# A change to a kernel

A Trainium2 kernel in raw Bass. Each change is traced through the code before it is run; then its result is given, and at the end why.

## The inputs

From the reference program:

~~~python
D_MODEL = 1024
BATCH = 1
SEQ = 1024
DEPTH = 2
GRID_W = 64
HEAD_DIM = 64
BLOCK = 128
A_HEADS = 8
A_KV = 2
B_HEADS = 8
B_KV = 2
WINDOW = 128
C_HEADS = 16
NA_ROWS = 8
NA_COLS = 16
MEM_LEN = 256
M_HEADS = 4
M_HEAD_DIM = 128
MEM_W = M_HEADS * M_HEAD_DIM
REL_BUCKETS = 32
REL_MAX_DIST = 128
ROPE_THETA = 10000.0
EPS = 1e-6
MIX_EVEN = A_HEADS * HEAD_DIM + B_HEADS * HEAD_DIM + MEM_W
MIX_ODD = C_HEADS * HEAD_DIM + MEM_W
SPLIT_EVEN = [A_HEADS * HEAD_DIM, A_KV * HEAD_DIM, A_KV * HEAD_DIM,
              B_HEADS * HEAD_DIM, B_KV * HEAD_DIM, B_KV * HEAD_DIM,
              MEM_W, MIX_EVEN]
SPLIT_ODD = [C_HEADS * HEAD_DIM, C_HEADS * HEAD_DIM, C_HEADS * HEAD_DIM,
             MEM_W, MIX_ODD]
IN_EVEN = sum(SPLIT_EVEN)
IN_ODD = sum(SPLIT_ODD)
N_EVEN = (DEPTH + 1) // 2
N_ODD = DEPTH // 2
DEPTH_2 = 1
N_MIXERS = 4
POOL_WINDOWS = (2, 4, 8, 16)
POOL_GROUP = D_MODEL // len(POOL_WINDOWS)
S5_GROUP = 16
S5_GROUPS = D_MODEL // S5_GROUP
S5_STATE = 64
def setup_inputs(seed=0):
    out = dict(first_inputs(seed))
    for name, value in second_inputs(seed + 1).items():
        if name != "x":
            out[name + "_2"] = value
    return out
def setup_inputs(seed=0):
    import zlib
    import numpy as np
    out = dict(_drawn_inputs(seed))
    spreads = {}
    factors = {'norm_gain': 5.195,
     'mem_norm_gain': 8.0,
     'q_norm_a': 8.0,
     'k_norm_a': 8.0,
     'sink_b': 8.0,
     'rel_bias': 3.097,
     'norm_mix_g_2': 4.008,
     'norm_ffn_g_2': 4.763,
     'pool_b_2': 6.988,
     'ffn_conv_b_2': 8.0}
    for name, (base, spread) in spreads.items():
        noise = np.random.default_rng([zlib.crc32(name.encode()), seed]).standard_normal(out[name].shape)
        drawn = base * np.exp(spread * noise) if base else spread * noise
        out[name] = __import__('jax').numpy.asarray(drawn.astype(out[name].dtype))
    for name, factor in factors.items():
        out[name] = (out[name] * factor).astype(out[name].dtype)
    return out
~~~

## The kernel

This version passes the check below. Parts that the changes do not touch are left out, as marked.

~~~python
# ... lines 1 to 5 stand in the diff
F = mybir.dt.float32
R = mybir.dt.float32r
ALU = mybir.AluOpType
ACT = mybir.ActivationFunctionType
AX = mybir.AxisListType
S = 1024
DM = 1024
MEM = 256
EPS = 1e-6
NEG = -1e30
HID = 2816
HT_TILES = HID // 128
RPITCH = 64
# ... lines 19 to 22 left out
class Engine:
    def __init__(self, name, sem):
        self.name, self.sem, self.count, self.queue, self.seen = name, sem, 0, [], {}
    def wait(self, *tokens):
        for t in tokens:
# ... lines 28 to 33 left out
            if self.seen.get(id(sem), 0) < value:
                self.seen[id(sem)] = value
                self.queue.append(lambda e, s=sem, v=value: e.wait_ge(s, v))
    def do(self, fn, *tokens):
        self.wait(*tokens)
        self.count += 1
        self.queue.append(lambda e, f=fn, s=self.sem: f(e).then_inc(s, 1))
        return (self.sem, self.count)
# ... lines 42 to 47 left out
def dma(eng, dsem, out, in_, *tokens):
    eng.wait(*tokens)
    dsem.count += 16
    eng.queue.append(lambda e: e.dma_start(out, in_).then_inc(dsem.sem, 16))
    return (dsem.sem, dsem.count)
def build(nc, d):
    ctx = ExitStack()
    with ctx:
        def sb(name, shape, dt=F):
            return ctx.enter_context(nc.sbuf_tensor(name, shape, dt))
        def sem(name):
# ... lines 59 to 71 stand in the diff
        EO = sb("EO", [128, 3072])
        ID = sb("ID", [128, 128])
        ON = sb("ON", [128, 1])
        MH = sb("MH", [128, 1])
        COL = sb("COL", [128, NCOL])
        CM = sb("CM", [128, 64])
        ST = sb("ST", [128, 8, 4])
        RD = sb("RD", [128, 2, 2, 2])
        SK = sb("SK", [128, 8])
# ... lines 81 to 85 left out
        PS = ctx.enter_context(nc.psum_tensor("PS", [128, 8, 512], F))
        B_S, B_PT, B_O, B_X = 2, 4, 6, 7
        GQ = EO[:, 2944:3072].rearrange("p (a f) -> p a f", a=2)
        def q_at(slot, part, a=0, b=S):
            o = slot * 2048 + part * 1024
            return QKV[:, o + a:o + b]
        def k_at(slot, x, part, a=0, b=S):
# ... lines 93 to 99 left out
        PE, ACTE, DVE, POOL, SP = (Engine(n, sem("s_" + n)) for n in ("pe", "act", "dve", "pool", "sp"))
# ... lines 101 to 107 left out
        def last(engine):
            return (engine.sem, engine.count)
# ... lines 110 to 115 left out
        dma(SP, d_const, SK[:, :], bass.AP(d["sink"].tensor, 0, [[0, 128], [1, 8]]))
# ... lines 117 to 121 left out
        bank_free = [[] for _ in range(8)]
        free = {}
        toks = {}
# ... lines 125 to 128 left out
        def add_units(us):
            first, tiles = len(subs), []
# ... lines 131 to 160 left out
        def w_cols(src, k0, kn, cols):
            n = sum(c[1] for c in cols)
            def pieces(slot):
                v = WR[:, slot, 0:kn * n].rearrange("p (k n) -> p k n", n=n)
                at, out = 0, []
# ... lines 166 to 171 left out
        def w_rows(src, tiles, c0):
            def pieces(slot):
                out = []
                for k, runs in enumerate(tiles):
                    at = 0
# ... lines 177 to 181 left out
        def products(first, tiles, n, nh, out, rhs, rtok, out_free):
            k0, t, total = 0, None, sum(tiles)
            for j, m in enumerate(tiles):
                if n == nh - 1:
                    ahead(first + j)
                elif j == 0:
                    ahead(first)
                w = (first + j) % NSPL
                sides = [rhs(k0 + k) for k in range(m)]
                def mms(e, k0=k0, w=w, sides=sides):
                    for k, (rh, rl) in enumerate(sides):
                        wh, wl = WS[:, w, 0, 128 * k:128 * k + 128], WS[:, w, 1, 128 * k:128 * k + 128]
                        e.matmul(out, wh, rh, start=k0 + k == 0, stop=False)
                        e.matmul(out, wh, rl, start=False, stop=False)
                        x = e.matmul(out, wl, rh, start=False, stop=k0 + k == total - 1)
                    return x
                t = PE.do(mms, spl_tok[first + j], out_free if j == 0 else None, [rtok(k0 + k) for k in range(m)])
# ... lines 199 to 205 stand in the diff
            nt = n // 128
            for c in range(8):
                sl = c % 2
                sq = ACTE.do(lambda e, c=c, sl=sl: e.activation(P[:, sl, 0:n], src(c), ACT.Square), t_in[c], free.get(f"P{sl}"))
                def sums(e, c=c, sl=sl):
                    for t in range(nt):
                        m = e.matmul(PS[:, B_X, t:t + 1], P[:, sl, 128 * t:128 * t + 128], ON[:, :],
# ... lines 213 to 228 left out
        def norm_split(src, n, t_r, bank, col, dst, t_dst, t_in, ring):
# ... lines 230 to 232 left out
            for h in range(n // w):
                row = []
                for c in range(8):
# ... lines 236 to 246 left out
                    free[k] = [hi, lo]
                    row.append([hi, lo])
                bank_free[bank + h] = [t]
# ... lines 250 to 256 stand in the diff
                    deferred.remove(g)
        def pump():
            if cursor["gen"] is None:
                if cursor["task"] >= len(tasks):
                    if deferred:
# ... lines 262 to 273 stand in the diff
            while name not in done:
                assert pump(), name
            while deferred:
                step_deferred()
# ... lines 278 to 298 stand in the diff
            if scale == 1.0:
                return DVE.do(lambda e: e.tensor_tensor(lo, src, f32(hi), ALU.subtract), t, *waits)
            return DVE.do(lambda e: e.scalar_tensor_tensor(out=lo, in0=src, scalar=scale, in1=f32(hi),
                                                           op0=ALU.mult, op1=ALU.subtract), t, *waits)
        def hi_lo(src, hi, lo, scale, t, *waits):
            th = hi_of(hi, src, scale, t, *waits)
            return [th, lo_of(lo, src, hi, scale, th, *waits)]
        HALF = (slice(0, 64), slice(64, 128))
        def put_q(ps, slot, a, b, scale, t, *waits):
            out = []
            for x in (0, 1):
                dst = q_at(slot, x, a, b)
                me, other = HALF[x], HALF[1 - x]
                th = hi_of(dst[me, :], ps[me, :], scale, t, *waits)
                out += [th, lo_of(dst[other, :], ps[me, :], dst[me, :], scale, th, *waits)]
# ... lines 314 to 325 left out
        def evac_q(key, slot, scale):
            def evac(n, ps, t):
                r = put_q(ps, slot, 512 * n, 512 * n + 512, scale, t, free.get(f"Q{slot}"))
                bank_free[n] = r
                toks.setdefault(key, []).extend(r)
            return evac
        def evac_qm(key, slot, scale):
            def evac(n, ps, t):
                a, b = 512 * n, 512 * n + 512
                r = hi_lo(ps, q_at(slot, 0, a, b), q_at(slot, 1, a, b), scale, t, free.get(f"Q{slot}"))
                bank_free[n] = r
                toks.setdefault(key, []).extend(r)
            return evac
        def evac_k(key, slot):
            def evac(n, ps, t):
                r = put_k(ps, slot, 512 * n, 512 * n + 512, t, free.get(f"KV{slot}"))
                bank_free[n] = r
                toks.setdefault(key, []).extend(r)
            return evac
        def turn(e, src):
            for i in range(4):
                m = e.transpose(PS[:, B_X, 128 * i:128 * i + 128], src[:, 128 * i:128 * i + 128], ID[:, :])
            return m
        def evac_v(key, slot):
            v = v_at(slot).rearrange("p (t h x c) -> p t h x c", t=8, h=2, x=2)
            def evac(n, ps, t):
                c = ACTE.do(lambda e: e.activation(F1[:, :], ps, ACT.Copy), t, free.get("F1"))
                bank_free[n] = [c]
                yield
                tt = PE.do(lambda e: turn(e, F1), c, bank_free[B_X], t_c)
                free["F1"] = [tt]
                src = PS[:, B_X, :].rearrange("p (t h c) -> p t h c", t=4, h=2)
                r = hi_lo(src, v[:, 4 * n:4 * n + 4, :, 0, :], v[:, 4 * n:4 * n + 4, :, 1, :], 1.0, tt, free.get(f"KV{slot}"))
                bank_free[B_X] = r
                toks.setdefault(key, []).extend(r)
            return evac
        def evac_gate(key):
            def evac(n, ps, t):
                sl = SG[:, 512 * n:512 * n + 512]
# ... lines 365 to 371 stand in the diff
                sl = slice(512 * n, 512 * n + 512)
                x = DVE.do(lambda e: e.tensor_tensor(X[:, oc, sl], X[:, oc, sl], ps, ALU.add), t, toks["x"][oc])
                bank_free[n] = [x]
                toks["x"][oc] = [x]
            return evac
        COS = EO[:, 0:512].rearrange("p (t f) -> p t f", t=8)
        SIN = EO[:, 512:1024].rearrange("p (t f) -> p t f", t=8)
        def evac_rope(key, gi, put):
            def evac(n, ps, t):
# ... lines 381 to 406 left out
                x4 = DVE.do(lambda e: e.tensor_tensor(A, A, B, ALU.add), x3_)
                free["RB"] = [x4]
                yield
                t2 = PE.do(lambda e: turn(e, A), x4, bank_free[B_X])
                free["RA"] = [t2]
                r = put(PS[:, B_X, :], 512 * n, 512 * n + 512, t2)
# ... lines 413 to 424 stand in the diff
                banks = [B_S, B_S + 1] if nk > 512 else [B_S + t % 2]
                cut = nk // 2 if nk > 512 else nk
                def f(e):
                    for i, b in enumerate(banks):
                        o = PS[:, b, 0:cut]
                        a0 = kt0 * 128 + i * cut
                        qt = slice(128 * t, 128 * t + 128)
                        if mem:
                            m0 = 256 * mem_head(chunk)
                            qh, ql = q_at(q_slot, 0)[:, qt], q_at(q_slot, 1)[:, qt]
                            kh, kl = k_at(kv_slot, 0, 0)[:, m0:m0 + 256], k_at(kv_slot, 0, 1)[:, m0:m0 + 256]
                            e.matmul(o, qh, kh, start=True, stop=False)
                            e.matmul(o, qh, kl, start=False, stop=False)
                            m = e.matmul(o, ql, kh, start=False, stop=True)
                        else:
                            q = q_at(q_slot, h)[:, qt]
                            e.matmul(o, q, k_at(kv_slot, h, 0, a0, a0 + cut), start=True, stop=False)
# ... lines 442 to 467 stand in the diff
                    free[b_key] = [m0]
                    if sink is not None:
                        mx = DVE.do(lambda e: e.tensor_scalar(st[:, 1:2], st[:, 0:1], SK[:, sink[h]:sink[h] + 1], -1.0,
# ... lines 471 to 484 stand in the diff
                blocks = [(k, (0, 1)) for k in both] + [(k, (0,)) for k in span[0] if k not in both] + [(k, (1,)) for k in span[1] if k not in both]
                banks, used = [[]], 0
                for k, who in blocks:
                    if used + 128 * len(who) > 512:
                        banks.append([])
                        used = 0
# ... lines 491 to 497 stand in the diff
                def f(e):
# ... lines 499 to 505 stand in the diff
                bank_free[B_PT + pb] = r
                return pb, r, tt
            def values(h, blocks, pb, r, first, final):
                def f(e):
                    for i, (k, who, at) in enumerate(blocks):
                        n = 128 * len(who)
                        o = PS[:, B_O, 256 * h + 128 * who[0]:256 * h + 128 * who[0] + n]
                        hi, lo = PT[:, pb, 0, at:at + n], PT[:, pb, 1, at:at + n]
                        a, z = first and i == 0, final and i == len(blocks) - 1
                        if mem:
                            vv = v_at(kv_slot)[:, 512 * mem_head(chunk) + 256 * k:512 * mem_head(chunk) + 256 * k + 256]
                            e.matmul(o, vv[:, 0:128], hi, start=a, stop=False)
                            e.matmul(o, vv[:, 0:128], lo, start=False, stop=False)
                            m = e.matmul(o, vv[:, 128:256], hi, start=False, stop=z)
                        else:
                            vv = v_at(kv_slot)[:, 256 * k + 128 * h:256 * k + 128 * h + 128]
                            e.matmul(o, vv, hi, start=a, stop=False)
                            m = e.matmul(o, vv, lo, start=False, stop=z)
                    return m
                t = PE.do(f, r, tv, bank_free[B_O] if first else None)
# ... lines 526 to 532 stand in the diff
                    for x in (0, 1):
                        for h in range(nh):
                            w = 128 // nh
                            m = e.matmul(PS[w * h:w * h + w, B_X, 128 * x:128 * x + 128],
                                         RD[:, pp % 2, x, h:h + 1].to_broadcast([128, w]), ID[:, :], start=True, stop=True)
                    return m
                tr = PE.do(spread, recips, bank_free[B_X], t_c)
# ... lines 540 to 546 stand in the diff
                    bank_free[B_O] = [y]
                else:
                    c = [ACTE.do(lambda e, x=x: e.activation(YB[HALF[x], :], PS[HALF[1 - x], B_O, 256 * x:256 * x + 256], ACT.Copy),
                                 t_o, free.get("YB")) for x in (0, 1)]
                    s = [DVE.do(lambda e, x=x: e.tensor_tensor(YB[HALF[x], :], YB[HALF[x], :], PS[HALF[x], B_O, 256 * x:256 * x + 256],
                                                               ALU.add), c) for x in (0, 1)]
# ... lines 553 to 555 left out
                toks[f"y{chunk}"] = [y]
                if pp % 2 == 1:
                    n = pp // 2
                    def store():
# ... lines 560 to 623 stand in the diff
            return QKV[:, 2048 * part + 256 * c:2048 * part + 256 * c + 256]
        toks["x"] = [[t] for t in t_x]
        def ht(part, c):
            return HT[:, part, c, :]
        def ht_rhs(k, a, b):
# ... lines 629 to 638 left out
        for layer in (0, 1):
# ... lines 640 to 647 left out
            for h in range(4):
                def ev(n, ps, t, h=h, layer=layer):
# ... lines 650 to 652 left out
                    def tr(e):
# ... lines 654 to 686 left out
        def rtok(n, k):
            return toks["rhs"][n][k]
# ... lines 689 to 693 left out
        def window_bias():
            ob = EO[0:33, 2048:2560]
            t1 = dma(SP, d_vec, ob, d["onehot"], free["EO"])
            for h in range(8):
                k = f"VB{h % 2}"
                vb = YS[:, h % 2, :]
# ... lines 700 to 705 left out
            for i in range(3):
                free[f"YS{i}"] = [free["VB0"], free["VB1"]]
            return [free["VB0"], free["VB1"]]
        t_vec = window_bias()
        def in_units(w, cols):
            return [w_cols(w, 0, 4, cols), w_cols(w, 4, 4, cols)]
        def pairs_of(base, j):
# ... lines 713 to 738 stand in the diff
                hi = ACTE.do(lambda e, sl=sl: e.activation(y_dst(11, 0)[:, sl], SG[:, sl], ACT.Copy), toks["y11"], free["KV1"])
                lo = DVE.do(lambda e, sl=sl: e.tensor_tensor(y_dst(11, 1)[:, sl], SG[:, sl], f32(y_dst(11, 0)[:, sl]), ALU.subtract),
                            hi, free["KV1"])
                free[f"SG{n}"] = [hi, lo]
                rr.append([hi, lo])
# ... lines 744 to 746 left out
            for oc in range(8):
                us = [w_rows(w_out, [last_rows[8 + k] for k in range(4)], 128 * oc)]
# ... lines 749 to 755 left out
        def reload_tasks(layer):
            toks["yp"] = {}
            def gen():
                ring = 0
                t_ht = last(PE)
                for c in range(11):
                    wait = t_ht if c < 8 else (free["Q0"] if c == 8 else free["KV1"])
                    rr = []
                    for n in range(2):
                        sl = slice(512 * n, 512 * n + 512)
# ... lines 766 to 768 left out
                        ld = dma(SP, d_ys[i], YS[:, i, :], d["yd"][c, :, sl], toks[f"yd{c}{n}"], free.get(f"YS{i}"))
                        hi = ACTE.do(lambda e, i=i, c=c, sl=sl: e.activation(y_dst(c, 0)[:, sl], YS[:, i, :], ACT.Copy), ld, wait)
                        lo = (POOL, DVE)[n].do(lambda e, i=i, c=c, sl=sl: e.tensor_tensor(y_dst(c, 1)[:, sl], YS[:, i, :], f32(y_dst(c, 0)[:, sl]),
                                                                                          ALU.subtract), hi, ld, wait)
                        free[f"YS{i}"] = [hi, lo]
                        rr.append([hi, lo])
# ... lines 775 to 781 stand in the diff
            order = [("m", j) for j in range(4)] + [("a", j) for j in range(4)] + [("b", j) for j in range(4)]
            def q_task(i):
                kind, j = order[i]
                key, slot = f"q0{i}", i % 2
                if kind == "m":
                    proj(key, in_units(w, [(1536 + 128 * j, 128)]), evac_qm(key, slot, sm), ht_rhs, rtok)
# ... lines 788 to 794 left out
                else:
                    if j == 0:
                        proj("kb", in_units(w, [(1280, 128)]), evac_k("kb", 0), ht_rhs, rtok)
                        proj("vb", in_units(w, [(1408, 128)]), evac_v("vb", 0), ht_rhs, rtok)
                    proj(key, in_units(w, pairs_of(768, j)), evac_q(key, slot, s8), ht_rhs, rtok)
            def rows(i):
                kind, j = order[(i + 0)]
                return {"m": [(1024 + 128 * j, 128)], "a": pairs_of(0, j), "b": pairs_of(512, j)}[kind]
            def att_of(i, g):
# ... lines 804 to 812 stand in the diff
                o = (2048, 1024)[j % 2]
                bt = EO[:, o:o + 768].rearrange("p (h n) -> p h n", h=2)
                for x in (0, 1):
                    src = bass.AP(d["bvec"].tensor, (j + 4 * x) * 65536 + 127, [[511, 128], [1, 384]])
                    tb = dma(SP, d_bias, bt[:, x, :], src, t_vec, free["RA"], free["RB"], free.get(f"BT{j % 2}"))
                def bias(t, h):
# ... lines 819 to 826 stand in the diff
            order = [("m", j) for j in range(4)] + [("c", j) for j in range(8)]
            def q_task(i):
                kind, j = order[i]
                key, slot = f"q1{i}", i % 2
                if kind == "m":
                    proj(key, in_units(w, [(3072 + 128 * j, 128)]), evac_qm(key, slot, sm), ht_rhs, rtok)
                else:
                    kv = (j + 1) % 2
                    proj(f"kc{j}", in_units(w, [(1024 + 128 * j, 128)]), evac_k(f"kc{j}", kv), ht_rhs, rtok)
                    proj(f"vc{j}", in_units(w, [(2048 + 128 * j, 128)]), evac_v(f"vc{j}", kv), ht_rhs, rtok)
                    proj(key, in_units(w, [(128 * j, 128)]), evac_q(key, slot, s8), ht_rhs, rtok)
            def rows(i):
                kind, j = order[i]
                return [(1024 + 128 * j, 128)] if kind == "m" else [(128 * j, 128)]
            def att_of(i, g):
# ... lines 842 to 848 stand in the diff
                    head = 2 * j + x
                    for half in (0, 1):
                        off = head * 64 * 960 + (1 - half) * RPITCH + 15
                        tb = dma(SP, d_bias, ed[HALF[half], :], bass.AP(d["rpb"].tensor, off, [[959, 64], [1, 896]]),
                                 free["EO"], free.get(f"CB{x}"))
                    edge.append(ed)
                    inner.append(inn)
                for x in (0, 1):
# ... lines 857 to 859 left out
                    DVE.do(lambda e, x=x: e.memset(inner[x][0:64, 512:640], NEG), t2)
                    DVE.do(lambda e, x=x: e.memset(inner[x][64:128, 0:64], NEG), t2)
                    ready.append(DVE.do(lambda e, x=x: e.memset(inner[x][64:128, 576:640], NEG), t2))
                def bias(t, h):
                    if 2 <= t <= 5:
                        return inner[h], ready[h], f"CB{h}"
# ... lines 866 to 873 stand in the diff
            for i in range(4):
                free[f"NT{i}"] = [free["BIAS"], free["RA"], free["RB"], free["EO"]]
            toks["rhs"] = norm_split(xs, S, r, B_S, col, ht, free["HT"], toks["x"], HRING)
# ... lines 877 to 894 left out
        bank_free[B_S] = bank_free[B_S + 1] = [t]
        pool_first, _ = add_units([w_cols(d["pool_w"][g], 0, 2, [(0, 256)]) for g in range(4)])
# ... lines 897 to 922 left out
        bank_free[B_S] = bank_free[B_S + 1] = [h]
# ... lines 924 to 955 left out
        plan = []
        for g0, g1 in groups:
# ... lines 958 to 961 left out
            for oc in range(8):
                c0 = [(128 * oc, 128)]
                us = [w_cols(d["ffn_out"], g0, 4, c0), w_cols(d["ffn_out"], g0 + 4, g1 - g0 - 4, c0)]
# ... lines 965 to 971 left out
        for i, (kind, j, base, g0, g1, first, tiles) in enumerate(plan):
# ... lines 973 to 987 left out
            if kind == "in":
# ... lines 989 to 992 left out
                c2 = ACTE.do(lambda e, T=T, ps=ps, w=w, col=col: e.activation(T, ps, ACT.Identity, bias=COL[:, C_CB + col:C_CB + col + 1],
                                                                              scale=w[2]), t, buf_free[bi])
                c1 = DVE.do(lambda e, T=T, ps=ps, w=w: e.scalar_tensor_tensor(out=T[:, 1:S], in0=ps[:, 0:S - 1], scalar=w[1], in1=T[:, 1:S],
                                                                             op0=ALU.mult, op1=ALU.add), c2)
                c0 = DVE.do(lambda e, T=T, ps=ps, w=w: e.scalar_tensor_tensor(out=T[:, 2:S], in0=ps[:, 0:S - 2], scalar=w[0], in1=T[:, 2:S],
# ... lines 998 to 1018 left out
        SP.wait(t_out, t_vec, (d_y[0].sem, d_y[0].count), (d_y[1].sem, d_y[1].count), (d_mkv.sem, d_mkv.count))
        block = ctx.enter_context(nc.Block())
        @block.sync
        def _(e):
            SP.run(e)
        @block.scalar
        def _(e):
            ACTE.run(e)
        @block.vector
        def _(e):
            DVE.run(e)
        @block.gpsimd
        def _(e):
            POOL.run(e)
        @block.tensor
        def _(e):
            PE.run(e)
def shape_constants():
    f = np.float32
    tok = np.arange(S)
# ... lines 1039 to 1058 left out
def kernel(**inputs):
# ... lines 1060 to 1070 left out
    arrays = dict(
        xT=a["x"][0].T, memT=a["mem"][0].T, cols=cols, qn=a["q_norm_a"][0], kn=a["k_norm_a"][0],
        sink=a["sink_b"][0], relb=a["rel_bias"], rpb=np.repeat(padded.reshape(16, 1, 15 * RPITCH), 64, axis=1),
        w_in_even=a["w_in_even"][0], w_in_odd=a["w_in_odd"][0], w_out_even=a["w_out_even"][0],
        w_out_odd=a["w_out_odd"][0], w_mem=a["w_mem_kv"], pool_w=a["pool_w_2"][0], ffn_in=a["ffn_w_in_2"][0],
# ... lines 1076 to 1089 left out
~~~

## The check

Each version is built for the chip and then run in the instruction-level simulator with its race detector on. The run must end, and the outputs must be finite and agree with the reference within bounds. A version can fail by a data race, a semaphore race, a deadlock, NaN or inf, wrong values, a read of memory that it has not written, or a refusal by the build. The simulator fills memory that was never written with NaN and refuses most reads of bytes that still belong to an earlier tile.

## Change 1, to the kernel above

~~~diff
--- before.py
+++ after.py
@@ -1,5 +1,6 @@
 import math
 from contextlib import ExitStack
+from types import SimpleNamespace
 import numpy as np
 import concourse.bass as bass
 from concourse import mybir
@@ -59,13 +60,14 @@
             return ctx.enter_context(nc.semaphore(name))
         HT = sb("HT", [128, 2, 8, S], R)
         X = sb("X", [128, 8, S])
-        YS = sb("YS", [128, 3, 512])
         YB = sb("YB", [128, 256])
         NRAW, NSPL = 3, 6
         WR = sb("WR", [128, NRAW, 512])
         WS = sb("WS", [128, NSPL, 2, 256], R)
         QKV = sb("QKV", [128, 16384], R)
-        P = sb("P", [128, 2, 1024])
+        PY = sb("PY", [128, 3584])
+        P = PY[:, 0:2048].rearrange("p (a n) -> p a n", a=2)
+        YS = PY[:, 2048:3584].rearrange("p (a n) -> p a n", a=3)
         PT = sb("PT", [128, 2, 2, 512], R)
         F1 = sb("F1", [128, 512])
         SG = sb("SG", [128, S])
@@ -199,7 +201,7 @@
                 if n == nh - 1:
                     spl_free[w] = [t]
                 k0 += m
-                if j % 2 == 1 and j < len(tiles) - 1:
+                if j < len(tiles) - 1:
                     yield
             return t
         def norm_stats(src, n, t_in, stat, bank, between=lambda: None):
@@ -250,7 +252,7 @@
                 out.append(row)
             return out
         tasks, done, deferred = [], {}, []
-        cursor = {"task": 0, "gen": None}
+        cursor = {"task": 0, "gen": None, "at": 0}
         def step_deferred():
             for g in list(deferred):
                 if next(g, "end") == "end":
@@ -262,12 +264,12 @@
                         step_deferred()
                         return True
                     return False
-                cursor["gen"] = tasks[cursor["task"]][1]()
+                cursor["gen"], cursor["at"] = tasks[cursor["task"]][1](), 0
+            cursor["at"] += 1
             if next(cursor["gen"], "end") == "end":
                 done[tasks[cursor["task"]][0]] = True
                 cursor["task"] += 1
-                cursor["gen"] = None
-                return pump()
+                cursor["gen"], cursor["at"] = None, 0
             step_deferred()
             return True
         def require(name):
@@ -278,21 +280,33 @@
         def run_dense():
             while pump():
                 pass
-        def proj(name, us, evac, rhs, rtok, width=S):
+        def run_upto(n):
+            while cursor["task"] < n:
+                pump()
+            while deferred:
+                step_deferred()
+        def proj(name, us, evac, rhs, rtok, width=S, apart=False):
             first, tiles = add_units(us)
+            w = min(width, 512)
+            nh = width // w
+            def half(n):
+                t = yield from products(first, tiles, n, nh, PS[:, n, 0:w], lambda k: rhs(k, n * w, n * w + w),
+                                        lambda k: rtok(n, k), bank_free[n])
+                toks["rhs_done"] = [t]
+                g = evac(n, PS[:, n, 0:w], t)
+                if g is not None:
+                    next(g, None)
+                    deferred.append(g)
             def gen():
-                w = min(width, 512)
-                nh = width // w
                 for n in range(nh):
-                    t = yield from products(first, tiles, n, nh, PS[:, n, 0:w], lambda k: rhs(k, n * w, n * w + w),
-                                            lambda k: rtok(n, k), bank_free[n])
-                    toks["rhs_done"] = [t]
-                    g = evac(n, PS[:, n, 0:w], t)
-                    if g is not None:
-                        next(g, None)
-                        deferred.append(g)
-                    yield
-            tasks.append((name, gen))
+                    yield from half(n)
+                    if n < nh - 1:
+                        yield
+            if apart:
+                for n in range(nh):
+                    tasks.append((f"{name}:{n}", lambda n=n: half(n), len(tiles)))
+            else:
+                tasks.append((name, gen, nh * len(tiles)))
         def hi_of(hi, src, scale, t, *waits):
             return ACTE.do(lambda e: e.activation(hi, src, ACT.Copy, scale=scale), t, *waits)
         def lo_of(lo, src, hi, scale, t, *waits):
@@ -365,7 +379,7 @@
                 th = ACTE.do(lambda e: e.activation(sl, ps, ACT.Tanh, scale=0.5), t, free.get(f"SG{n}"))
                 r = DVE.do(lambda e: e.scalar_tensor_tensor(out=sl, in0=sl, scalar=1.0, in1=ps, op0=ALU.add, op1=ALU.mult), th)
                 bank_free[n] = [r]
-                toks.setdefault(key, []).append(r)
+                toks[f"{key}:{n}"] = [r]
             return evac
         def evac_x(oc):
             def evac(n, ps, t):
@@ -413,12 +427,12 @@
                 bank_free[B_X] = r
                 toks.setdefault(key, []).extend(r)
             return evac
-        counter = {"pt": 0, "st": 0}
+        counter = {"pt": 0, "st": 0, "p": 0}
         late = []
         def flush_late():
             while late:
                 late.pop(0)()
-        def attention(chunk, gate_key, q_slot, kv_slot, heads, keys, wants, bias=None, sink=None, mem=False, q_scale_rows=None):
+        def attention(chunk, gate_key, q_slot, kv_slot, heads, keys, wants, slots, bias=None, sink=None, mem=False, wide=False):
             tq, tk, tv = (toks[x] for x in wants)
             def qk(t, h):
                 kt0, nk = keys(t)
@@ -442,26 +456,24 @@
                             m = e.matmul(o, q, k_at(kv_slot, h, 1, a0, a0 + cut), start=False, stop=True)
                     return m
                 return PE.do(f, tq, tk, *[bank_free[b] for b in banks]), banks, nk, cut
-            def soft(t, h, pp, scores):
+            n_slots, slot_cols = slots
+            def maxima(t, h, scores):
                 tok, banks, nk, cut = scores
-                sl = t % 2
+                sl = counter["p"] % n_slots
+                counter["p"] += 1
                 st = ST[:, counter["st"] % 8, :]
                 counter["st"] += 1
-                pf = free.get(f"P{sl}")
-                den = st[:, 2:3]
+                p = PY[:, slot_cols * sl:slot_cols * sl + nk]
                 def two(ap):
                     return ap.rearrange("p (b n) -> p b n", n=cut)
                 s_in = PS[:, banks[0]:banks[0] + len(banks), 0:cut]
-                p_out = P[:, sl, 0:nk]
                 if bias is None:
                     mx = DVE.do(lambda e: e.tensor_reduce(st[:, 1:2], s_in, AX.XY, ALU.max, negate=True), tok)
-                    ex = ACTE.do(lambda e: e.activation(two(p_out), s_in, ACT.Exp, bias=st[:, 1:2], accum_out=den), mx, pf)
-                    for b in banks:
-                        bank_free[b] = [ex]
                 else:
                     b_ap, b_tok, b_key = bias(t, h)
-                    m0 = DVE.do(lambda e: e.tensor_tensor_reduce(out=two(p_out), in0=s_in, in1=two(b_ap), scale=1.0, scalar=NEG,
-                                                                 op0=ALU.add, op1=ALU.max, accum_out=st[:, 0:1]), tok, pf, b_tok)
+                    m0 = DVE.do(lambda e: e.tensor_tensor_reduce(out=two(p), in0=s_in, in1=two(b_ap), scale=1.0, scalar=NEG,
+                                                                 op0=ALU.add, op1=ALU.max, accum_out=st[:, 0:1]),
+                                tok, free.get(f"W{sl}"), b_tok)
                     for b in banks:
                         bank_free[b] = [m0]
                     free["BIAS"] = [m0]
@@ -471,14 +483,27 @@
                                                               ALU.max, ALU.mult), m0, t_c)
                     else:
                         mx = DVE.do(lambda e: e.tensor_scalar(st[:, 1:2], st[:, 0:1], -1.0, None, ALU.mult), m0)
-                    ex = ACTE.do(lambda e: e.activation(p_out, p_out, ACT.Exp, bias=st[:, 1:2], accum_out=den), mx)
-                rd = RD[:, pp % 2, sl, h:h + 1]
+                return mx, sl, st, p, (s_in, two, banks)
+            def exps(t, h, pp, got):
+                mx, sl, st, p, (s_in, two, banks) = got
+                den = st[:, 2:3]
+                if bias is None:
+                    ex = ACTE.do(lambda e: e.activation(two(p), s_in, ACT.Exp, bias=st[:, 1:2], accum_out=den), mx, free.get(f"W{sl}"))
+                    for b in banks:
+                        bank_free[b] = [ex]
+                else:
+                    ex = ACTE.do(lambda e: e.activation(p, p, ACT.Exp, bias=st[:, 1:2], accum_out=den), mx)
+                rd = RD[:, pp % 2, t % 2, h:h + 1]
                 dn = ex
                 if sink is not None:
                     es = ACTE.do(lambda e: e.activation(st[:, 3:4], SK[:, sink[h]:sink[h] + 1], ACT.Exp, bias=st[:, 1:2]), mx)
-                    dn = DVE.do(lambda e: e.tensor_tensor(den, den, st[:, 3:4], ALU.add), ex, es)
-                rc = DVE.do(lambda e: e.reciprocal(rd, den), dn, free.get(f"RD{pp % 2}"))
-                return ex, rc
+                    dn = [ex, es]
+                def recip():
+                    if sink is None:
+                        return DVE.do(lambda e: e.reciprocal(rd, den), dn, free.get(f"RD{pp % 2}"))
+                    d2 = DVE.do(lambda e: e.tensor_tensor(den, den, st[:, 3:4], ALU.add), dn)
+                    return DVE.do(lambda e: e.reciprocal(rd, den), d2, free.get(f"RD{pp % 2}"))
+                return ex, recip, sl
             def plan(pp):
                 span = [range(keys(t)[0], keys(t)[0] + keys(t)[1] // 128) for t in (2 * pp, 2 * pp + 1)]
                 both = [k for k in span[0] if k in span[1]]
@@ -491,7 +516,7 @@
                     banks[-1].append((k, who, used))
                     used += 128 * len(who)
                 return span, banks
-            def turn_weights(pp, h, ex, span, blocks):
+            def turn_weights(ex, span, blocks, slots):
                 pb = counter["pt"] % 2
                 counter["pt"] += 1
                 n = sum(128 * len(b[1]) for b in blocks)
@@ -499,7 +524,7 @@
                     for k, who, at in blocks:
                         for i, x in enumerate(who):
                             c = 128 * (k - span[x][0])
-                            m = e.transpose(PS[:, B_PT + pb, at + 128 * i:at + 128 * i + 128], P[:, x, c:c + 128], ID[:, :])
+                            m = e.transpose(PS[:, B_PT + pb, at + 128 * i:at + 128 * i + 128], PY[:, slot_cols * slots[x] + c:slot_cols * slots[x] + c + 128], ID[:, :])
                     return m
                 tt = PE.do(f, ex, bank_free[B_PT + pb], t_c)
                 r = hi_lo(PS[:, B_PT + pb, 0:n], PT[:, pb, 0, 0:n], PT[:, pb, 1, 0:n], 1.0, tt, free.get(f"PT{pb}"))
@@ -526,7 +551,7 @@
                 free[f"PT{pb}"] = [t]
                 return t
             def finish(pp, t_o, recips):
-                require(gate_key)
+                require(f"{gate_key}:{pp // 2}")
                 a = 256 * pp
                 nh = len(heads)
                 def spread(e):
@@ -540,7 +565,7 @@
                 free[f"RD{pp % 2}"] = [tr]
                 sg = SG[:, a:a + 256]
                 g = DVE.do(lambda e: e.scalar_tensor_tensor(out=sg, in0=PS[:, B_X, 0:256], scalar=0.5, in1=sg, op0=ALU.mult, op1=ALU.mult),
-                           tr, toks[gate_key])
+                           tr, toks[f"{gate_key}:{pp // 2}"])
                 bank_free[B_X] = [g]
                 if mem:
                     y = DVE.do(lambda e: e.tensor_tensor(sg, PS[:, B_O, 0:256], sg, ALU.mult), g, t_o)
@@ -560,64 +585,88 @@
                         w = dma(SP, d_y[n], d["yd"][chunk, :, 512 * n:512 * n + 512], SG[:, 512 * n:512 * n + 512], y)
                         free[f"SG{n}"] = [w]
                         toks[f"yd{chunk}{n}"] = [w]
-                    if chunk == 11:
-                        free[f"SG{n}"] = [y]
-                    else:
-                        free[f"SG{n}"] = [y]
+                    free[f"SG{n}"] = [y]
+                    if chunk != 11:
                         late.append(store)
-            pend = None
-            recips = {}
+            def release(t_o):
+                free[f"KV{kv_slot}"] = [t_o]
+            return SimpleNamespace(heads=heads, wide=wide, q_slot=q_slot, qk=qk, maxima=maxima, exps=exps, plan=plan, turn=turn_weights,
+                                   values=values, finish=finish, release=release, recips={}, slots=slots)
+        pend = {"job": None, "slots": None}
+        def finish_job(job, from_bank=0):
+            for i in range(from_bank, len(job.banks)):
+                job.t_o = job.a.values(job.h, job.banks[i], *job.got[i][:2], i == 0, i == len(job.banks) - 1)
+            if job.h == len(job.a.heads) - 1:
+                if job.pp == 3:
+                    job.a.release(job.t_o)
+                return True
+            return False
+        def turn_job(job, i):
+            job.got.append(job.a.turn(job.ex, job.span, job.banks[i], job.slots))
+            if i == len(job.banks) - 1:
+                for sl in job.slots:
+                    free[f"W{sl}"] = [job.got[-1][2]]
+        def drain():
+            job = pend["job"]
+            pend["job"] = None
+            if job is None:
+                return
+            for i in range(len(job.banks)):
+                if i >= 2:
+                    job.t_o = job.a.values(job.h, job.banks[i - 2], *job.got[i - 2][:2], i == 2, False)
+                turn_job(job, i)
+            yield
+            if finish_job(job, max(len(job.banks) - 2, 0)):
+                yield
+                job.a.finish(job.pp, job.t_o, job.a.recips[job.pp])
+        def stream(a):
+            if pend["slots"] != a.slots:
+                yield from drain()
+                for sl in range(4):
+                    free[f"W{sl}"] = [last(PE), free["PALL"]]
+                pend["slots"] = a.slots
+                for i in range(3):
+                    free[f"YS{i}"] = free["W0"]
             for pp in range(4):
-                for h in range(len(heads)):
-                    s0 = qk(2 * pp, h)
-                    tail = ()
-                    if pend:
-                        p_pp, p_h, ex, span, banks = pend
-                        got = []
-                        for i, blocks in enumerate(banks):
-                            if i == 2:
-                                yield
-                            if i >= 2:
-                                values(p_h, banks[i - 2], *got[i - 2][:2], i == 2, False)
-                            got.append(turn_weights(p_pp, p_h, ex, span, blocks))
-                        free["P0"] = free["P1"] = [got[-1][2]]
-                        tail = range(max(len(banks) - 2, 0), len(banks))
-                    e0, r0 = soft(2 * pp, h, pp, s0)
+                for h in range(len(a.heads)):
+                    job = pend["job"]
+                    nb = len(job.banks) if job else 0
+                    m0 = a.maxima(2 * pp, h, a.qk(2 * pp, h))
+                    if not a.wide:
+                        m1 = a.maxima(2 * pp + 1, h, a.qk(2 * pp + 1, h))
+                    for i in range(min(nb, 2)):
+                        turn_job(job, i)
+                    e0 = a.exps(2 * pp, h, pp, m0)
+                    if not a.wide:
+                        e1 = a.exps(2 * pp + 1, h, pp, m1)
                     yield
-                    for i in tail:
-                        t_o = values(p_h, banks[i], *got[i][:2], i == 0, i == len(banks) - 1)
-                    s1 = qk(2 * pp + 1, h)
-                    e1, r1 = soft(2 * pp + 1, h, pp, s1)
+                    for i in range(2, nb):
+                        job.t_o = job.a.values(job.h, job.banks[i - 2], *job.got[i - 2][:2], i == 2, False)
+                        turn_job(job, i)
+                    if a.wide:
+                        m1 = a.maxima(2 * pp + 1, h, a.qk(2 * pp + 1, h))
+                        e1 = a.exps(2 * pp + 1, h, pp, m1)
+                    a.recips.setdefault(pp, [])
+                    a.recips[pp].append(e0[1]())
+                    if job and finish_job(job, max(nb - 2, 0)):
+                        job.a.finish(job.pp, job.t_o, job.a.recips[job.pp])
+                    a.recips[pp].append(e1[1]())
+                    span, banks = a.plan(pp)
+                    pend["job"] = SimpleNamespace(a=a, pp=pp, h=h, ex=[e0[0], e1[0]], slots=(e0[2], e1[2]), span=span, banks=banks, got=[])
+                    yield
                     flush_late()
-                    if pend and p_h == len(heads) - 1:
-                        yield
-                        finish(p_pp, t_o, recips[p_pp])
-                    recips.setdefault(pp, []).extend([r0, r1])
-                    pend = (pp, h, [e0, e1], *plan(pp))
-                    yield
-            p_pp, p_h, ex, span, banks = pend
-            got = []
-            for i, blocks in enumerate(banks):
-                if i >= 2:
-                    yield
-                    values(p_h, banks[i - 2], *got[i - 2][:2], i == 2, False)
-                got.append(turn_weights(p_pp, p_h, ex, span, blocks))
-            free["P0"] = free["P1"] = [got[-1][2]]
-            yield
-            for i in range(max(len(banks) - 2, 0), len(banks)):
-                t_o = values(p_h, banks[i], *got[i][:2], i == 0, i == len(banks) - 1)
-            yield
-            finish(p_pp, t_o, recips[p_pp])
-            free[f"Q{q_slot}"] = [t_o]
-            free[f"KVN{kv_slot}"] = [t_o]
+            free[f"Q{a.q_slot}"] = [last(PE)]
         def interleave(att, upto, steps):
             owed, left = 0.0, steps
             for _ in att:
                 if cursor["task"] < upto or deferred:
-                    todo = 4 * (upto - cursor["task"])
-                    owed += todo / max(left, 1)
-                    while owed >= 1 and (cursor["task"] < upto or deferred):
-                        pump()
+                    todo = sum(t[2] for t in tasks[cursor["task"]:upto]) - (cursor["at"] if cursor["task"] < upto else 0)
+                    owed += max(todo, 1) / max(left, 1)
+                    while owed >= 1:
+                        if cursor["task"] < upto:
+                            pump()
+                        else:
+                            step_deferred()
                         owed -= 1
                 left -= 1
         def mem_dst(part, c):
@@ -713,26 +762,32 @@
             return [(base + 64 * j, 64), (base + 64 * (4 + j), 64)]
         def chunk_loop(layer, order, q_task, rows, w_in, gate0, w_out, att_of, steps_of):
             last_rows = [rows(i) for i in range(12)]
+            def gate_task(i):
+                g = f"g{layer}{i}"
+                proj(g, in_units(w_in, [(gate0 + c, m) for c, m in rows(i)]), evac_gate(g), ht_rhs, rtok, apart=True)
+            pend["slots"] = None
+            free["PALL"] = [free.get("P0"), free.get("P1"), t_vec]
             q_task(0)
-            run_dense()
+            gate_task(0)
+            run_upto(len(tasks) - 1)
             for i in range(12):
-                g = f"g{layer}{i}"
-                proj(g, in_units(w_in, [(gate0 + c, m) for c, m in rows(i)]), evac_gate(g), ht_rhs, rtok)
-                att = att_of(i, g)
+                att = stream(att_of(i, f"g{layer}{i}"))
                 if i < 11:
                     q_task(i + 1)
+                    gate_task(i + 1)
+                    upto = len(tasks) - 1
                 else:
                     reload_tasks(layer)
                     for oc in range(8):
                         us = [w_rows(w_out, [last_rows[4 * q + k] for k in range(4)], 128 * oc) for q in range(2)]
                         proj(f"o{layer}{oc}", us, evac_x(oc), ht_rhs, lambda n, k: toks["yp"][k][n])
-                interleave(att, len(tasks), steps_of(i))
-                for k in ("0", "1"):
-                    if "KVN" + k in free:
-                        free["KV" + k] = free.pop("KVN" + k)
+                    upto = len(tasks)
+                interleave(att, upto, steps_of(i))
                 if i < 11:
-                    run_dense()
-                flush_late()
+                    run_upto(upto)
+            for _ in drain():
+                pump()
+            free["P0"] = free["P1"] = [last(PE)]
             rr = []
             for n in range(2):
                 sl = slice(512 * n, 512 * n + 512)
@@ -775,7 +830,7 @@
                     toks["yp"][c] = rr
                     if c % 3 == 2:
                         yield
-            tasks.append((f"reload{layer}", gen))
+            tasks.append((f"reload{layer}", gen, 4))
         s8, sm = 0.125, 128 ** -0.5
         def even_layer():
             w = d["w_in_even"]
@@ -804,9 +859,9 @@
                 kind, j = order[i]
                 slot = i % 2
                 if kind == "m":
-                    return attention(i, g, slot, 0, [0], lambda t: (0, 256), (f"q0{i}", "mk0", "mv0"), mem=True)
+                    return attention(i, g, slot, 0, [0], lambda t: (0, 256), (f"q0{i}", "mk0", "mv0"), (4, 256), mem=True)
                 if kind == "a":
-                    return attention(i, g, slot, 1, [0, 1], lambda t: (0, 1024), (f"q0{i}", "ka", "va"))
+                    return attention(i, g, slot, 1, [0, 1], lambda t: (0, 1024), (f"q0{i}", "ka", "va"), (3, 1024), wide=True)
                 def keys(t):
                     lo, hi = max(t - 1, 0), min(t + 2, 8)
                     return lo, 128 * (hi - lo)
@@ -819,8 +874,8 @@
                     lo, hi = max(t - 1, 0), min(t + 2, 8)
                     a = 128 * (lo - t + 1)
                     return bt[:, h, a:a + 128 * (hi - lo)], tb, f"BT{j % 2}"
-                return attention(i, g, slot, 0, [0, 1], keys, (f"q0{i}", "kb", "vb"), bias=bias, sink=[j, j + 4])
-            chunk_loop(0, order, q_task, rows, w, 2048, d["w_out_even"], att_of, lambda i: 9 if i < 4 else 27 if i < 8 else 20)
+                return attention(i, g, slot, 0, [0, 1], keys, (f"q0{i}", "kb", "vb"), (4, 384), bias=bias, sink=[j, j + 4])
+            chunk_loop(0, order, q_task, rows, w, 2048, d["w_out_even"], att_of, lambda i: 8 if i < 4 else 16)
         c_keys = {0: (0, 4), 1: (0, 4), 2: (0, 5), 3: (1, 5), 4: (2, 5), 5: (3, 5), 6: (4, 4), 7: (4, 4)}
         def odd_layer():
             w = d["w_in_odd"]
@@ -842,7 +897,7 @@
                 kind, j = order[i]
                 slot = i % 2
                 if kind == "m":
-                    return attention(i, g, slot, 0, [0], lambda t: (0, 256), (f"q1{i}", "mkv1", "mkv1"), mem=True)
+                    return attention(i, g, slot, 0, [0], lambda t: (0, 256), (f"q1{i}", "mkv1", "mkv1"), (4, 256), mem=True)
                 edge, inner, ready = [], [], []
                 for x in (0, 1):
                     ed, inn = EO[:, 1536 * x:1536 * x + 896], EO[:, 1536 * x + 896:1536 * x + 1536]
@@ -866,8 +921,8 @@
                     a = 64 * ({0: 7, 1: 5, 6: 3, 7: 1}[t] - 1)
                     return edge[h][:, a:a + 512], ready[h], f"CB{h}"
                 return attention(i, g, slot, (j + 1) % 2, [0, 1], lambda t: (c_keys[t][0], 128 * c_keys[t][1]),
-                                 (f"q1{i}", f"kc{j}", f"vc{j}"), bias=bias)
-            chunk_loop(1, order, q_task, rows, w, 3584, d["w_out_odd"], att_of, lambda i: 9 if i < 4 else 22)
+                                 (f"q1{i}", f"kc{j}", f"vc{j}"), (3, 640), bias=bias, wide=True)
+            chunk_loop(1, order, q_task, rows, w, 3584, d["w_out_odd"], att_of, lambda i: 8 if i < 4 else 16)
         def between_layers(col):
             run_dense()
             r = norm_stats(xs, S, toks["x"], SS, B_S)
~~~

### Trace

1. Hunks in order.
 - Import of `SimpleNamespace`.
 - `YS` and `P` become views of `PY` [128, 3584]: `P` is columns 0:2048, `YS` is 2048:3584.
 - `products` yields after each unit except the last.
 - `cursor` gains `at`; `pump` no longer recurses at a task's end; `run_upto` is added; `proj` gains `apart`; tasks become triples.
 - `evac_gate` writes `toks[f"{key}:{n}"]`.
 - `soft` splits into `maxima` and `exps`, with slots `W0..W3` chosen by `counter["p"] % n_slots`.
 - `turn_weights` reads `PY` at slot columns; `finish` requires `gate:pp//2`.
 - `drain`, `stream`, `finish_job`, `release` replace the old loop; `pend` outlives a chunk.
 - `chunk_loop` places the gate task one chunk ahead; `reload` and `attention` calls get sizes.

2. Space. Old: `YS` 1536 and `P` 2048 columns. New: 3584 columns. The sum is equal, and the slots 4x256, 3x1024=3072, 4x384=1536, 3x640=1920 all fit in 3584. Slot 2 of the 1024 kind covers 2048:3072, which is `YS` 0 and 1.

3. Does `YS` hold live data in attention? `window_bias` uses `YS[:, h % 2, :]` and its tokens are in `t_vec`. `chunk_loop` puts `t_vec` into `free["PALL"]`, and `stream` sets `W0..W3` to `[last(PE), free["PALL"]]` when the slot kind changes. Nested lists appear to be accepted by `wait` (`free["P0"]` lists are passed elsewhere already). The reload writes `YS` under `free["YS{i}"]`, set at the kind change to `free["W0"]`, a start-of-kind token. At reload, `W` slots of the last kind are in use: even, `b`, 1536 columns, below 2048; odd, `c`, 3x640=1920, below 2048. Neither touches `YS`. The token set at entry to `b` is `last(PE)` after the drain, hence after the `a` transposes that read slot 2. For layer 1, the kind goes None, m, c; the reload of layer 0 wrote `YS` and nothing of m or c writes there. That closes by column arithmetic.

4. Do the W waits cover the writer? In `stream`, pp=0, h=0: `maxima` (with bias) writes `p` on DVE waiting `W{sl}`; without bias `exps` writes on ACT waiting `W{sl}`. `W{sl}` is set by `turn_job` at the last bank to the final transpose. Wide a: slots 3, two per job. Job 0 uses 2,0; job 1 uses 1, then 2. Order in the loop for job 1: first maxima in slot 1, turns 0 and 1, exps in slot 1, yield, remaining turns (setting W2, W0), then second maxima/exps in slot 2. With nk=1024, both=8 blocks of 256, 4 banks, so the turns finish in the second loop before `e1`. Job 2 uses 0, 1: slot 0 was freed in job 1. Good. Four-slot: job 0 uses 0,1; job 1 uses 2,3; its turns free 0,1 before job 2.

5. Job counts with three slots of 640, `c`: t=0,1 give 4 blocks each, 2 banks; t=2,3: spans 0-4 and 1-5, both=1..4 (4x256: 2 banks), plus two singles of 128, so 3 banks. Behind a job with 3 banks, the slot that the next job's second tile takes is freed as bank 2 turns before it. With 2 banks, `turn_job` i=1 completes before `e0`. Closes.

6. Kind b: t=0 has 2 blocks, t=1 has 3, both=2, one single: 512+128, 2 banks. Interior: both 2, singles 2: 512+256, 2 banks. `min(nb, 2)` completes all. Good. Kind m: 2 blocks of 256 = 512, one bank.

7. Score banks in non-wide mode: two `qk` run before `exps`. `banks = [B_S + t % 2]` for nk<=512; t=2pp and 2pp+1 differ. For m, bias None: bank released in `exps`; `qk` for both happens earlier, waiting `bank_free[b]` from the prior pair. For b, nk at most 384, one bank. For c wide, nk 640 takes both, or 512 takes one; each `qk` waits on its bank_free, and `bank_free` is set by `m0` before the next `qk`. For a wide, `exps` of the first comes before `qk` of the second. Closes.

8. PT slots: `turn_weights` uses `counter["pt"] % 2`, `free["PT"]` is set by `values`. With 4 banks: turns 0,1, then values 0, turn 2, values 1, turn 3, then `finish_job` from 2. Two-deep, so `free` is always set first. In `drain`, the same order.

9. B_O: `values` first waits `bank_free[B_O]`, set in `finish` of the earlier pair. Within one pp, h=1 writes the other 256-column half: `first` with h=1 has `start=True` while h=0's group is complete (`z`), so clearing bits loses nothing. The wait on `bank_free[B_O]` for the next pp: job h=0 of pp+1's values are recorded after `finish(pp)`, since `finish_job` precedes in the earlier iteration. Good.
 For h=0 with span edges, the `who=(1,)` blocks write columns already covered by the (0,1) blocks; `start` over the first block with who=(0,1) covers all 256. At c, t=6,7 and t=0,1 have common keys. Fine.

10. `recips`: `recips[pp]` gets e0's appended before `finish_job`. `finish` for job with h last, pp_prev, uses `job.a.recips[job.pp]`, complete from the previous iteration. For m with one head: job pp=0's recips are both appended at its iteration; `finish` at pp=1 iteration. RD: `rd = RD[:, pp % 2, t % 2, h]` waits `free["RD{pp%2}"]`. Iteration pp=2 writes RD[0] at `e0[1]()`, before `finish(1)`; `finish(0)` ran in iteration 1 (m). For two heads, pp=1 h=0 iteration finishes pp=0. Then pp=2 has it set. Across chunks pp=0 of the next chunk, `RD[0]` last read by `finish(2)`, recorded already; `RD[1]` by `finish(3)`, recorded in the next chunk's first iteration, before its pp=1.

11. ST: index `counter["st"] % 8`. Two tiles at most between `maxima` and `recip`; reuse after 8 tiles. Does DVE write of `st[:,1:2]` for tile 8 later wait for ACT readers of tile 0? DVE ran `recip` of tile 0 waiting on `ex` (and `es`), so DVE has seen that. Both `ex` and `es` read `st[:,1:2]`. ACT's write of `den` at tile 8 against the DVE reciprocal read of tile 0: ACT waits `mx` of tile 8, later in DVE count than `rc` of tile 0, and the semaphore counts in-order completions. Good.

12. Q and KV release. `free["Q{slot}"] = [last(PE)]` at the end of `stream`; all `qk` of the chunk have been recorded. But `q_task(i+1)` writes slot (i+1)%2, last read by chunk i-1, whose stream ended. Good. KV: `release` sets `KV{kv_slot}` when the chunk's last job's values are recorded, which now falls in chunk i+1's first iterations. Writer for chunk i+2's `kc{j+2}` (odd) is queued during chunk i+1's stream: `proj(f"kc...")` evac reads `free["KV.."]` at recording time. During chunk i+1, the tasks of `q_task(i+2)` start in `interleave`'s pumps behind the leftover gate half, after stream's first yield. The job of chunk i is still pending at the first yield: its last `values` is recorded only after. Evac of kc occurs at the end of the first half, 2 units, thus 2 pumps.

13. Count: steps 16 for c; tasks per odd chunk: kc 4, vc 4, q 4, gate half 2 before upto plus one leftover from the earlier gate; about 16 less the held last one. `upto = len(tasks) - 1` leaves gate half 1 for later: 4+4+4+2 plus 2 leftover = 16 steps, 16 yields: one pump per yield. First yield: leftover gate half, pump 1 of 2; second yield: pump 2. `finish_job` runs between first and second yields. So kc evac comes after yield 4, with release done. At a kind change, `drain` yields first: extra pumps, also with leftover gate first; `drain` contains one or two yields, and kc0 goes to slot 1 and is produced for the transition in chunk 3 (m), whose KV users are slot 0.

14. Transition m to c: chunk 4's stream drains chunk 3's job; chunk 4's q_task(5) writes kc1 to slot (1+1)%2=0, used by m's `mkv1`. Drain, one yield for the turn, then `finish_job` records release of KV0, then a second yield. First two pumps are the leftover gate; kc1's evac needs two more. Released by then. Similarly even: `kb` written to KV0 in `q_task(8)`, during chunk 7; m ended at chunk 4. `ka` in slot 1 is read through chunk 7, and reused only by `y11`/reload.

15. Reload: `wait = t_ht if c < 8 else (free["Q0"] if c == 8 else free["KV1"])`. `t_ht = last(PE)` is taken when the generator starts, during chunk 11's stream. It must follow all readers of HT, including gate half 1 of chunk 11, which is the leftover task ahead of the reload in order; recorded before. c=8 uses `free["Q0"]`: chunk 10 used slot 0, `last(PE)` at its end covers its `qk`. c=9,10 go by `KV1`: in layer 1, chunk 11 has j=7, kv=(8)%2=0; chunk 10 has kv 1, released in chunk 11's first iteration. The reload must take c=9 after that.
 Chunk 11: tasks are the gate remnant 2, reload 4, eight out tasks of 2 halves with 3 units = 48; 54 pumps over 16 steps, 3.4 per yield. First yield: owed 54/16=3.4, so 3 pumps: two gate units, then reload's first pump, c=0..2. `_` second: after the second half, release and finish(3) of chunk 10 are recorded. Then c=3 onwards. So KV1 at c=9 is current.

16. Does reload c=10 have `toks["yd10..."]`? `store` is appended to `late` in `finish`; `flush_late` runs after the second yield of the first iteration, i.e. at the resume before the third. Second yield: owed accumulates: 0.375 + 51/15=3.4, so 3.775, 3 pumps. Reload at the second yield records c=3..5, c=6..8, and a third pump records c=9, c=10, and ends (c=11 is excluded by `range(11)`). Does the third pump come before `flush_late`? The generator is at the second `yield`, and `flush_late()` stands after it: `yield` then `flush_late()`. So at that point `toks["yd100"]` for chunk 10, n=0, exists (pp=1 flushed earlier), but n=1 from pp=3's `finish` is only in `late`.

17. Check of pump counts. Is `at` counted for the first task? At chunk 11 start, `cursor["task"]` is the gate half, after `run_upto(upto)`, with `at` 0. `len(tiles)` is the number of units; `in_units` returns two. But a `w_cols` of width 128 and 4 k-tiles is 512 columns, while a `WS` slot holds 256, so `add_units` splits each into two subunits; `tiles` comes from the hidden lines and `WS` takes 2 k-tiles per slot. Then len(tiles)=4 per `in_units` half, and out has 12 tiles / 2 = 6 per half: 12 per task, 96. Todo = 4+4+96=104; per yield 6.5.
 First yield: 6 pumps: gate 4, reload 2 (c=0..2, c=3..5). Second yield: owed 0.5 + 98/15=6.53, so 7.03, 7 pumps: reload c=6..8, then c=9, c=10 and end. The same place, under either split: `toks["yd101"]`, named as `f"yd{c}{n}"` for c=10, n=1, is read before `flush_late` records it.

18. Effect. In the reload, `toks[f"yd{c}{n}"]` is a direct dict index with no `get`. In layer 0, with that key never written before, this would raise `KeyError` while building. Does any earlier flush write it? Chunk 10's `finish(3)` is in chunk 11's first iteration, after its first yield; its `store` waits for `flush_late` after the second yield. No other printed flush precedes: `chunk_loop`'s own `flush_late()` was removed, and the old code flushed at the chunk's end. Layer 0 steps: the lambda gives 16 for i=11 as well, and b is not wide, with no kind change (b to b), so no drain yields.

19. Recheck whether pump could be slower: `pump` in `interleave` counts once per call; the reload yields at c=2,5,8 only, so it has 4 calls. Lines 766-768 are unseen: they stand inside the per-n loop before `ld`. Lines 766 to 768 fit a line such as `i = ring % 3` with its increment, and could hold a guard; a three-line gap could hold `if f"yd{c}{n}" not in toks: flush_late()`. The deciding gap is named and not guessed at; the printed index has no fallback.

20. Weighing. Slot, bank, ST, RD and KV accesses close. The remaining candidate is the ordering in steps 16 to 18: the printed code takes the token of chunk 10's second half before its store is queued, so the build is expected to stop with a missing key, unless the hidden lines flush. The alternative is a pass, with the riskiest access being slot 2 over `YS`, closed by `free[f"YS{i}"] = free["W0"]`.

Verdict before the run: the build refuses it (chance of passing: 42 in 100).

### Result

The version failed with a data race.

~~~text
RaceCondition: Single-core race (core 0)
WRITE(SG) without proper synchronization with prior op READ(SG) that updates d_y1 to 16, but this WRITE only waited on d_y1 >= 0. The prior op is SDMA packets on HWDGE queue of SP (qSPDynamicHW) engines 0,1,2,3,4,5,6,7,8,9,10,11,12,13,14,15 (#75 on engine 0).
Prior Instruction I-228 :  SP DMACopy wait:S[s_dve]>=103 out=[dt.float32@yd_set+512:[[1024, 128], [1, 512]]] in=[dt.float32@SG_set+512:[[1024, 128], [1, 512]]] queue=qSPDynamicHW mode=Copy oob_is_err=True cce_op=AluOpType.bypass single_packet=False ant_dge_precooked=True  update:S[d_y1]+=16
Current Instruction I-2092 : ACT Activation wait:S[s_dve]>=103 out=[dt.float32@SG_set+512:[[1024, 128], [1, 512]]] in=[dt.float32@PS_set+512:[[4096, 128], [1, 512]], 0, 0.5, 0] func=ActivationFunctionType.Tanh  update:S[s_act]++1
~~~

## Trying a fix

The DMA is the first store of SG columns 512:1024 (d_y1 reaches 16), so chunk 0's. Both it and the later Tanh wait for s_dve>=103, the `y` of finish(3). `finish` leaves free["SG1"] = [y] and queues `store` in `late`. If a half has four units, likely since `add_units` is left out, chunk 1 pumps 16 units over 8 yields: its gate half 1 evacuates at the second yield, between finish(3) and `flush_late()`. The early gate task set this off. At 4 pumps per yield (chunk 3), in chunk 11, or inside `drain` entering c, the evacuation even precedes finish(3), which would then use the next chunk's gate. A repair must record the store with `y` and hold pumps until the previous chunk's finish(3); marking those yields covers every rate.

~~~diff
--- before.py
+++ after.py
@@ -588,5 +588,5 @@
                     free[f"SG{n}"] = [y]
                     if chunk != 11:
-                        late.append(store)
+                        store()
             def release(t_o):
                 free[f"KV{kv_slot}"] = [t_o]
@@ -616,7 +616,7 @@
                     job.t_o = job.a.values(job.h, job.banks[i - 2], *job.got[i - 2][:2], i == 2, False)
                 turn_job(job, i)
-            yield
+            yield True
             if finish_job(job, max(len(job.banks) - 2, 0)):
-                yield
+                yield True
                 job.a.finish(job.pp, job.t_o, job.a.recips[job.pp])
         def stream(a):
@@ -640,5 +640,5 @@
                     if not a.wide:
                         e1 = a.exps(2 * pp + 1, h, pp, m1)
-                    yield
+                    yield job is not None and job.a is not a
                     for i in range(2, nb):
                         job.t_o = job.a.values(job.h, job.banks[i - 2], *job.got[i - 2][:2], i == 2, False)
@@ -659,6 +659,6 @@
         def interleave(att, upto, steps):
             owed, left = 0.0, steps
-            for _ in att:
-                if cursor["task"] < upto or deferred:
+            for hold in att:
+                if not hold and (cursor["task"] < upto or deferred):
                     todo = sum(t[2] for t in tasks[cursor["task"]:upto]) - (cursor["at"] if cursor["task"] < upto else 0)
                     owed += max(todo, 1) / max(left, 1)
~~~

The Tanh on half 1 now always takes the store's d_y1 token, and no gate unit is pumped before the old chunk's finish(3). The reload also finds chunk 10's token. Held yields still lower `left`, so later pumps are denser, but gate half 0 remains the last task, after finish(1). Stores enter SP earlier and wait only for recorded work, so no cycle arises. The main risk is a second fault that this race hid in the slots or the reload. Chance of passing: 72 in 100.

The patched version passed the check.

The run confirms that the race is gone and that no second fault stops the check; the patched version was not run on a chip. The patch cures the fault. The piece count was a guess at the left-out `add_units`. "always takes" is false: chunk 0's Tanh has no earlier store. "no gate unit" holds for half 1 alone; half 0's are pumped earlier. The patch gives up the pumps at held yields and the delayed store; holding only the gate's last piece would do. So "must" is too strong: a gate piece held until `flush_late()` had run would need no immediate store. No run tested the immediate store or the held yields alone.

## Why change 1 failed

A buffer may be overwritten only after every read of it, a queued store's included, and a token stands for a read only once that read is recorded. Before the change `chunk_loop` created a chunk's gate task after the previous chunk had finished all its pairs and called `flush_late()`, so `evac_gate` found `[w]`. "The early gate task set this off" names only part of the cause: the change also carries a chunk's last job into the next chunk's `stream` and removes the flush at the chunk's end, so `finish(3)` and its store are recorded among the pumps of the next gate half 1.

A chip could be harmed: the Trainium skill's architecture overview says engines are ordered only by semaphores, so `yd` could receive gate values.

The trace in hindsight. No step visited the life of `SG`. Step 1 listed `evac_gate`, and steps 13 and 17 counted the leftover gate half, without asking what `free.get(f"SG{n}")` holds when it evacuates. Step 13 puts its second pump at the second yield; step 16 puts `flush_late()` after that same yield. Joining the two gives the race.

Step 12's two pumps per half and step 13's 16 pumps for a `c` chunk disagree with step 17's four pieces; recounted, 8 + 8 + 8 + 4 + 4 = 32 over 16 steps. Step 14's "First two pumps" and "two more" carry the same miscount; each is four, and the release still comes first. Steps 15 and 17 also miscount the out tasks: the printed `us` has two `w_rows` of four k-tiles (`for q in range(2)`), so four pieces per half and 64 in all. Chunk 11 then has 4 + 4 + 64 = 72 pumps over 16 steps, four at the first yield (the gate half) and five at the second (the reload's four and one more). The pumps per yield in steps 15 to 17 are therefore wrong, though the reload still reaches c=10 at the second yield.

Steps 16 to 18 forecast a missing key. The message shows a built program, so that stop did not occur; what avoided it is not printed. In the patched version `finish` calls `store()` itself, and chunk 11's first yield is held, so chunk 10's key exists before the reload starts.

To carry over. When a change moves one chunk's tail past work that overwrites a shared buffer, check what the buffer's free token holds at the moment it is taken: every use that must come before the overwrite, queued stores included, has to be recorded by then.
